# A change to a kernel

A Trainium2 kernel in Tile for eight cores. Each change is traced through the code before it is run; then its result is given, and at the end why.

## The reference

~~~python
import jax, jax.numpy as jnp
from jax import lax
import numpy as np
D_MODEL = 1024
BATCH = 1
SEQ = 1024
DEPTH = 1
D_MIX = D_MODEL
D_A = D_MIX // 2
D_B = D_MIX - D_A
HEAD_DIM = 64
N_GROUPS_A = D_A // HEAD_DIM
N_GROUPS_B = D_B // HEAD_DIM
K_SHORT = 3
K_CONFORMER = 31
K_FFN = 3
D_FF = 2816
D_IN = 3 * D_A + 2 * D_B
RMS_EPS = 1e-6
LN_EPS = 1e-5
kernel_name = "hybrid_shortconv_conformer_convffn_block"
def rmsnorm(x, g):
    xf = x.astype(jnp.float32)
    y = xf * lax.rsqrt(jnp.mean(xf * xf, axis=-1, keepdims=True) + RMS_EPS)
    return (y * g.astype(jnp.float32)).astype(x.dtype)
def layernorm(x, g, b):
    xf = x.astype(jnp.float32)
    mu = jnp.mean(xf, axis=-1, keepdims=True)
    var = jnp.mean(jnp.square(xf - mu), axis=-1, keepdims=True)
    y = (xf - mu) * lax.rsqrt(var + LN_EPS)
    return (y * g.astype(jnp.float32) + b.astype(jnp.float32)).astype(x.dtype)
def dwconv(x, w):
    k, c = w.shape
    rhs = w[:, None, :].astype(x.dtype)
    return lax.conv_general_dilated(
        x, rhs, window_strides=(1,), padding=[(k // 2, k // 2)],
        dimension_numbers=("NWC", "WIO", "NWC"), feature_group_count=c)
def setup_float32(seed: int = 0) -> dict:
    key = jax.random.key(0)
    ks = jax.random.split(key, 16)
    f32 = jnp.float32
    def nrm(k, shape, scale):
        return jax.random.normal(k, shape, f32) * scale
    return {
        "x": jax.random.normal(ks[0], (BATCH, SEQ, D_MODEL), f32),
        "norm_mix_g": 1.0 + nrm(ks[1], (DEPTH, D_MODEL), 0.05),
        "w_in": nrm(ks[2], (DEPTH, D_MODEL, D_IN), D_MODEL ** -0.5),
        "conv_a_w": nrm(ks[3], (DEPTH, K_SHORT, D_A), K_SHORT ** -0.5),
        "conv_b_w": nrm(ks[4], (DEPTH, K_CONFORMER, D_B), K_CONFORMER ** -0.5),
        "conv_b_b": nrm(ks[5], (DEPTH, D_B), 0.02),
        "ln_b_g": 1.0 + nrm(ks[6], (DEPTH, D_B), 0.05),
        "ln_b_b": nrm(ks[7], (DEPTH, D_B), 0.02),
        "w_out": nrm(ks[8], (DEPTH, D_MIX, D_MODEL), D_MIX ** -0.5),
        "norm_ffn_g": 1.0 + nrm(ks[9], (DEPTH, D_MODEL), 0.05),
        "w_gate": nrm(ks[10], (DEPTH, D_MODEL, D_FF), D_MODEL ** -0.5),
        "w_up": nrm(ks[11], (DEPTH, D_MODEL, D_FF), D_MODEL ** -0.5),
        "conv_ffn_w": nrm(ks[12], (DEPTH, K_FFN, D_FF), K_FFN ** -0.5),
        "w_down": nrm(ks[13], (DEPTH, D_FF, D_MODEL), D_FF ** -0.5),
        "norm_final_g": 1.0 + nrm(ks[14], (D_MODEL,), 0.05),
    }
def reference_float32(x, norm_mix_g, w_in, conv_a_w, conv_b_w, conv_b_b, ln_b_g, ln_b_b,
              w_out, norm_ffn_g, w_gate, w_up, conv_ffn_w, w_down, norm_final_g):
    for l in range(DEPTH):
        h = rmsnorm(x, norm_mix_g[l])
        z = jnp.einsum("bsd,de->bse", h, w_in[l])
        a_h, a_bg, a_cg, b_val, b_gate = jnp.split(
            z, [D_A, 2 * D_A, 3 * D_A, 3 * D_A + D_B], axis=-1)
        y_a = a_bg * dwconv(a_cg * a_h, conv_a_w[l])
        u = b_val * jax.nn.sigmoid(b_gate)
        u = dwconv(u, conv_b_w[l]) + conv_b_b[l].astype(u.dtype)
        y_b = jax.nn.silu(layernorm(u, ln_b_g[l], ln_b_b[l]))
        y = jnp.concatenate([y_a, y_b], axis=-1)
        x = x + jnp.einsum("bse,ed->bsd", y, w_out[l])
        h = rmsnorm(x, norm_ffn_g[l])
        g = dwconv(jnp.einsum("bsd,df->bsf", h, w_gate[l]), conv_ffn_w[l])
        v = jnp.einsum("bsd,df->bsf", h, w_up[l])
        x = x + jnp.einsum("bsf,fd->bsd", jax.nn.silu(g) * v, w_down[l])
    return rmsnorm(x, norm_final_g)
_drawn_inputs = setup_float32
def setup_float32(seed=0):
    import zlib
    import numpy as np
    out = dict(_drawn_inputs(seed))
    spreads = {}
    factors = {'conv_b_b': 4.19, 'ln_b_b': 7.642}
    for name, (base, spread) in spreads.items():
        noise = np.random.default_rng([zlib.crc32(name.encode()), seed]).standard_normal(out[name].shape)
        drawn = base * np.exp(spread * noise) if base else spread * noise
        out[name] = __import__('jax').numpy.asarray(drawn.astype(out[name].dtype))
    for name, factor in factors.items():
        out[name] = (out[name] * factor).astype(out[name].dtype)
    return out
def setup_inputs():
    return {k: jnp.asarray(v).astype(jnp.bfloat16) for k, v in setup_float32(0).items()}
def reference(**inputs):
    out = reference_float32(**{k: v.astype(jnp.float32) for k, v in inputs.items()})
    return jax.tree.map(lambda v: v.astype(jnp.bfloat16), out)
~~~

## The kernel

This version passes the check below.

~~~python
import numpy as np
import concourse.bass as bass
from concourse import mybir
from concourse.libnrt import (
    TRN2_NUM_CORES_PER_NODE as NODE,
    PhysicalAddress,
    get_dma_mask_from_physical,
    logical_to_physical_core_id,
)
from concourse.kernels.custom_comms.operand import DstId, remote_transfer
BF = mybir.dt.bfloat16
F32 = mybir.dt.float32
F32R = mybir.dt.float32r
ACT = mybir.ActivationFunctionType
ALU = mybir.AluOpType
S, D, DFF = 1024, 1024, 2816
HALO = 16
NT = 288
XP = 96
NB = 130
NF = 11
KD = D // 128
DQ = D // 4
NS = 6
NRAW = 4
def input_shard_spec():
    return {
        "conv_a_w": (None, None, "hbm"),
        "conv_b_w": (None, None, "hbm"),
        "conv_b_b": (None, "hbm"),
        "w_gate": (None, None, "hbm"),
        "w_up": (None, None, "hbm"),
        "conv_ffn_w": (None, None, "hbm"),
        "w_down": (None, "hbm", None),
    }
def _phys(arm, r):
    lg = arm.logical - arm.logical % 8 + r
    return logical_to_physical_core_id(lg, arm.node_id_4 & 1, trn_type="TRN2")
def _split_engines(src, dsts, per):
    taken, masks = 0, []
    for d in dsts:
        free = get_dma_mask_from_physical(src, d) & ~taken
        mine = [e for e in range(16) if free >> e & 1][:per]
        assert len(mine) == per
        m = sum(1 << e for e in mine)
        taken |= m
        masks.append(m)
    return masks
def kernel(tc, ins, outs):
    nc = tc.nc
    out = outs[0]
    PE, V, A, G, SP = nc.tensor, nc.vector, nc.scalar, nc.gpsimd, nc.sync
    ET = mybir.EngineType
    I = {k: v for k, v in ins.items()}
    with (
        tc.tile_pool(name="cst", bufs=1) as cst,
        tc.tile_pool(name="wts", bufs=1) as wts,
        tc.tile_pool(name="act", bufs=1) as act,
        tc.tile_pool(name="wrk", bufs=3) as wrk,
        tc.tile_pool(name="wrk2", bufs=2) as wrk2,
        tc.psum_pool(name="psb", bufs=8) as psb,
        tc.manual_schedule(engines={ET.SP, ET.PE, ET.Pool}),
    ):
        front = tc.manual_schedule(engines={ET.DVE, ET.Activation})
        front.__enter__()
        def bank(shape, dt=F32):
            return psb.tile(shape, dt, name="bank", tag="bank")
        xt = [act.tile([XP, D], BF, name=f"xt{j}", tag=f"xt{j}") for j in range(3)]
        xo = act.tile([65, 2, D], BF, name="xo")
        wi = {s: wts.tile([128, KD, 256], BF, name=f"wi{s}") for s in range(4)}
        wi[4] = act.tile([128, KD, 260], BF, name="wi4", tag="wi4")[:, :, 0:256]
        wo = wts.tile([128, 8, D], BF, name="wo")
        FC = [(0, 2), (2, 4), (4, 6), (6, 8), (8, 11)]
        wg = [wts.tile([128, KD, (b - a) * 128], BF, name=f"wg{a}") for a, b in FC]
        wu = [wts.tile([128, KD, (b - a) * 128], BF, name=f"wu{a}") for a, b in FC]
        wd = [wts.tile([128, (b - a), D], BF, name=f"wd{a}") for a, b in FC]
        NVB = 41
        vrG = cst.tile([8, 128], BF, name="vrG")
        vrA = cst.tile([8, 128], BF, name="vrA")
        vrB = cst.tile([NVB, 128], BF, name="vrB")
        cw = cst.tile([32, 256], BF, name="cw")
        gfin = cst.tile([128, DQ], BF, name="gfin")
        gf = cst.tile([128, KD], BF, name="gf")
        mask = cst.tile([128, NB], F32, name="mask")
        edge = np.zeros((128, 2), dtype="float32")
        edge[:, 1] = 1.0
        edge_d = nc.inline_tensor(edge, name="edge")
        A.preload_act_table_set("silu_and_others")
        wz = cst.tile([128, 512], BF, name="wz")
        V.memset(wz[:], 0.0)
        V.memset(xt[0][0:HALO, :], 0.0)
        idf = cst.tile([128, 128], F32, name="idf")
        G.memset(cw[:].bitcast(F32), 0.0)
        G.memset(idf[:], 1.0)
        G.affine_select(out=idf[:], in_=idf[:], pattern=[[-1, 128]], compare_op=ALU.is_equal,
                        fill=0.0, base=0, channel_multiplier=1)
        G.memset(xt[2][64:XP, :].bitcast(F32), 0.0)
        G.dma_start(out=cw[0:31, :], in_=I["conv_b_w"][0])
        G.memset(xo[0:1, 0, :].bitcast(F32), 0.0)
        G.memset(xo[64:65, 1, :].bitcast(F32), 0.0)
        G.dma_start(out=vrA[0:6, :], in_=I["conv_a_w"][0].rearrange("t (o n) -> (t o) n", n=128))
        G.dma_start(out=vrA[6:8, :], in_=I["conv_b_b"][0].rearrange("(o n) -> o n", n=128))
        G.dma_start(out=gf[:], in_=I["norm_ffn_g"][0].rearrange("(p k) -> p k", k=KD))
        idb = cst.tile([128, 128], BF, name="idb")
        V.tensor_copy(idb[:], idf[:])
        onf = cst.tile([128, 128], F32R, name="onf")
        V.memset(onf[:].bitcast(F32), 1.0)
        onb = cst.tile([128, 128], BF, name="onb")
        V.memset(onb[:], 1.0)
        onl = cst.tile([128, 128], BF, name="onl")
        V.memset(onl[:], 1.0 / 512)
        nhalf = cst.tile([128, 4], F32, name="nhalf")
        V.memset(nhalf[:], -0.5)
        V.memset(mask[:], 1.0)
        eps = cst.tile([128, 1], F32, name="eps")
        V.memset(eps[:], 1e-6)
        m32 = cst.tile([128, 32], F32, name="m32")
        V.tensor_reduce(m32[:], idf[:].rearrange("p (j c) -> p c j", c=32), mybir.AxisListType.X, ALU.add)
        w_in = I["w_in"][0].rearrange("(k p) (s h c) -> s h p k c", p=128, s=5, h=2)
        w_out = I["w_out"][0].rearrange("(b j p) d -> b p j d", b=4, p=128)
        x = I["x"][0]
        SEG_H, SEG_BG, SEG_CG, SEG_V, SEG_G = range(5)
        def rows(vec):
            return vec.rearrange("(o n) -> o n", n=128)
        def rows2(mat):
            return mat.rearrange("t (o n) -> (t o) n", n=128)
        for arm in tc.SwitchCoreId([ET.SP], n=NODE):
            r = arm.logical % 8
            q, h = r // 2, r % 2
            def load_x(j):
                lo = 256 * q - HALO + XP * j
                a, b = max(lo, 0), min(lo + XP, S)
                SP.dma_start(out=xt[j][a - lo:b - lo, :], in_=x[a:b, :])
            load_x(1)
            SP.dma_start(out=vrG[:], in_=rows(I["norm_mix_g"][0]))
            load_x(0)
            load_x(2)
            for k in range(0, KD, 4):
                SP.dma_start(out=wi[SEG_G][:, k:k + 4, :], in_=w_in[SEG_G, h][:, k:k + 4, :])
            SP.dma_start(out=wi[SEG_V][:], in_=w_in[SEG_V, h])
            for s in (SEG_H, SEG_CG, SEG_BG):
                SP.dma_start(out=wi[s][:], in_=w_in[s, h])
        LD = []
        def load_wo(b):
            LD.append(SP.dma_start(out=wo[:, 2 * b:2 * b + 2, :], in_=w_out[b]))
        load_wo(2)
        load_wo(3)
        for arm in tc.SwitchCoreId([ET.SP], n=NODE):
            r = arm.logical % 8
            b0 = 128 * r - 1
            for a in range(2):
                lo = b0 + 65 * a
                c, d = max(lo, 0), min(lo + 65, S)
                SP.dma_start(out=xo[c - lo:d - lo, a, :], in_=x[c:d, :])
            for n, t, c in ((0, 0, r > 0), (1, NB - 1, r < 7)):
                SP.dma_start(out=mask[:, t:t + 1], in_=edge_d[:, int(c):int(c) + 1])
        offB = {"lg": 0, "lb": 4, "cf0": 8, "cf1": 8 + NF, "cf2": 8 + 2 * NF}
        SP.dma_start(out=vrB[0:4, :], in_=rows(I["ln_b_g"][0]))
        SP.dma_start(out=vrB[4:8, :], in_=rows(I["ln_b_b"][0]))
        SP.dma_start(out=vrB[8:41, :], in_=rows2(I["conv_ffn_w"][0]))
        wgs = I["w_gate"][0].rearrange("(p k) c -> p k c", p=128)
        wus = I["w_up"][0].rearrange("(p k) c -> p k c", p=128)
        wds = I["w_down"][0].rearrange("(f p) d -> p f d", p=128)
        load_wo(0)
        load_wo(1)
        for c, (a, b) in enumerate(FC):
            LD.append(SP.dma_start(out=wg[c][:], in_=wgs[:, :, a * 128:b * 128]))
            LD.append(SP.dma_start(out=wu[c][:], in_=wus[:, :, a * 128:b * 128]))
        for c, (a, b) in enumerate(FC):
            LD.append(SP.dma_start(out=wd[c][:], in_=wds[:, a:b, :]))
        for s in range(4):
            SP.dma_start(out=gfin[32 * s:32 * s + 32, :],
                         in_=I["norm_final_g"][DQ * s:DQ * s + DQ].partition_broadcast(32))
        def after(later, earlier, why):
            tc.add_manual_dep(later.ins, earlier.ins.name,
                              mybir.DependencyInfo(mybir.DependencyClass.Sync, mybir.DependencyReason.DATA),
                              reason=why)
        def ordered(later, earlier, why):
            tc.add_manual_dep(later.ins, earlier.ins.name,
                              mybir.DependencyInfo(mybir.DependencyClass.NoSync, mybir.DependencyReason.DATA),
                              reason=why)
        mark = cst.tile([1, 4], F32, name="mark")
        def loads_after_send(n, i):
            after(LD[n], G.memset(mark[:, i:i + 1], 0.0), "the exchange goes first")
        CV = act.tile([128, 4, NB], BF, name="CV")
        YA = act.tile([128, 4, NB], BF, name="YA")
        HP = act.tile([128, KD, NB], BF, name="HP")
        DR = act.tile([128, 4, DQ], BF, name="DR")
        res = [act.tile([128, 8, DQ], BF, name=f"res{p}") for p in range(4)]
        own_mark = act.tile([128, 4, 16], BF, name="own_mark")
        with tc.collective(replica_groups=[list(range(8))],
                           shared_outs=[CV[:], YA[:], HP[:], DR[:], *(t[:] for t in res), own_mark[:]], sems=12) as cc:
            s_cv, s_ya, s_h = cc.sems[:3]
            s_d, s_f, s_sent = cc.sems[3:7], cc.sems[7:11], cc.sems[11]
            def warm(n, cols):
                pz = bank([128, cols])
                for _ in range(n):
                    PE.matmul(pz[:], wz[:, 0:128], wz[:, 0:cols], start=True, stop=True, skip_group_check=True)
            warm(4, 512)
            warm(1, 416)
            def columns(src, n, name, copy=V.tensor_copy):
                pv = bank([128, n], BF)
                PE.transpose(pv[:], src[:], idb[:n, :n])
                v = cst.tile([128, n], F32, name=name)
                copy(v[:], pv[:])
                return v
            xT = act.tile([128, KD, NT], BF, name="xT", tag="xT")
            ssq = act.tile([XP, 3], F32, name="ssq")
            junk = act.tile([128, D], BF, name="junk", tag="junk")
            vG = columns(vrG, 8, "vG")
            def x_tile(n, j):
                pt = bank([128, KD, XP], BF)
                for k in range(KD):
                    PE.transpose(pt[:, k, :], xt[j][:, k * 128:(k + 1) * 128], idb[:XP, :XP])
                for k in range(0, KD, 4):
                    V.tensor_tensor(xT[:, k:k + 4, XP * j:XP * (j + 1)], pt[:, k:k + 4, :],
                                    vG[:, k:k + 4].unsqueeze(2).to_broadcast([128, 4, XP]), ALU.mult)
                A.activation(junk[:XP, :], xt[j][:], ACT.Square, accum_out=ssq[:, n:n + 1])
            ms = act.tile([XP, 3], F32, name="ms")
            rs = act.tile([XP, 3], F32, name="rs")
            def x_rstd(a, b):
                G.tensor_scalar(ms[:, a:b], ssq[:, a:b], 1.0 / D, 1e-6, ALU.mult, ALU.add)
                G.tensor_tensor(rs[:, a:b], ms[:, a:b], nhalf[:XP, a:b], ALU.pow)
            def proj(seg, i, lo=0, hi=NT, mid=None, at=3, p=None, xs=None, ks=range(KD)):
                p = p or bank([128, NT])
                for k in ks:
                    PE.matmul(p[:, lo:hi], wi[seg][:, k, 128 * i:128 * (i + 1)],
                              xs[:, k, lo - 14:hi - 14] if xs else xT[:, k, lo:hi],
                              start=(k == 0), stop=(k == KD - 1), skip_group_check=True)
                    if mid and k == at:
                        mid()
                return p
            XT2 = 2 * XP
            x_tile(0, 1)
            x_tile(1, 0)
            x_rstd(0, 2)
            warm(1, 440)
            x_tile(2, 2)
            x_rstd(2, 3)
            pw = bank([128, 8, 8])
            for g in range(8):
                for s in range(4):
                    PE.matmul(pw[32 * s:32 * s + 32, g, :], cw[:, 32 * g:32 * g + 32],
                              idb[0:32, s:s + 29:4], start=True, stop=True,
                              tile_position=(0, 32 * s), skip_group_check=True)
            R = act.tile([128, NT], F32, name="R")
            dgs = {j: act.tile([XP, XP], F32R, name=f"dgx{j}") for j in range(3)}
            def x_diag(n, j):
                A.activation(dgs[j][:], idf[:XP, :XP], ACT.Copy, scale=rs[:, n:n + 1])
            x_diag(0, 1)
            x_diag(1, 0)
            wst = cst.tile([128, 64], F32, name="wst")
            A.copy(wst[:], pw[:].rearrange("p g k -> p (g k)"))
            x_diag(2, 2)
            pg0 = proj(SEG_G, 0, 0, XT2, ks=range(4))
            pg1 = proj(SEG_G, 1, 0, XT2, ks=range(4))
            proj(SEG_G, 0, 0, XT2, p=pg0, ks=range(4, KD))
            proj(SEG_G, 1, 0, XT2, p=pg1, ks=range(4, KD))
            pr = bank([128, XT2])
            for j in (1, 0):
                PE.matmul(pr[:, XP * j:XP * (j + 1)], onf[:XP, :], dgs[j][:], start=True, stop=True)
            V.tensor_copy(R[:, :XT2], pr[:])
            proj(SEG_G, 0, XT2, NT, p=pg0)
            proj(SEG_G, 1, XT2, NT, p=pg1)
            pr = bank([128, XP])
            PE.matmul(pr[:], onf[:XP, :], dgs[2][:], start=True, stop=True)
            W4 = cst.tile([128, 64, 32], BF, name="W4")
            def taps(i):
                G.tensor_tensor(W4[:, 32 * i:32 * i + 32, :],
                                wst[:, 32 * i:32 * i + 32].unsqueeze(2).to_broadcast([128, 32, 32]),
                                m32[:].unsqueeze(1).to_broadcast([128, 32, 32]), ALU.mult)
            taps(0)
            NW = 286
            u4 = act.tile([128, 8, NW], BF, name="u4", tag="u4")
            Yt = act.tile([128, 4, 258], BF, name="Yt")
            R2 = act.tile([128, NT], F32, name="R2")
            U = [act.tile([128, NT + 4], BF, name=f"u{i}") for i in range(2)]
            gts = [act.tile([128, NT], BF, name=f"gt{i}") for i in range(2)]
            def gate_in(i, pg, a, b):
                V.tensor_tensor(gts[i][:, a:b], pg[:, a:b], R[:, a:b], ALU.mult)
            def gate(i):
                th = wrk2.tile([128, NT], BF, name="th")
                A.activation(th[:], gts[i][:], ACT.Tanh, scale=0.5)
                return th
            def half_gate(th):
                w = wrk2.tile([128, NT], F32, name="w")
                V.scalar_tensor_tensor(w[:], th[:], 1.0, R[:], ALU.add, ALU.mult)
                return w
            def gated(i, w, pv_):
                V.scalar_tensor_tensor(U[i][:, :NT], pv_[:], 0.5, w[:], ALU.mult, ALU.mult)
            def replicate(i):
                for g in range(4):
                    pu = bank([128, NW])
                    for s in range(4):
                        PE.matmul(pu[32 * s:32 * s + 32, :], idb[:, 32 * g:32 * g + 32], U[i][:, s:s + NW],
                                  start=True, stop=True, tile_position=(0, 32 * s), skip_group_check=True)
                    if g % 2 == 0:
                        A.copy(u4[:, 4 * i + g, :], pu[:])
                    else:
                        V.tensor_copy(u4[:, 4 * i + g, :], pu[:])
            def conv_b(i, vA):
                pc = bank([128, 258])
                for k in range(8):
                    for g in range(4):
                        PE.matmul(pc[32 * g:32 * g + 32, :], W4[:, (4 * i + g) * 8 + k, :],
                                  u4[:, 4 * i + g, 4 * k:4 * k + 258], start=(k == 0), stop=(k == 7),
                                  tile_position=(0, 32 * g), skip_group_check=True)
                A.activation(Yt[:, 2 + i, :], pc[:], ACT.Identity, bias=vA[:, 6 + i:7 + i])
            def pair_send(idx, dst, sem):
                for arm in tc.SwitchCoreId([ET.Pool], n=NODE):
                    r = arm.logical % 8
                    h = r % 2
                    me, pa = _phys(arm, r), _phys(arm, r ^ 1)
                    masks = _split_engines(me, [me, me, pa, pa], 4)
                    tr = []
                    for t, (m, d) in enumerate(zip(masks, (me, me, pa, pa))):
                        a = PhysicalAddress.from_phys(d)
                        blk = h if t < 2 else 1 - h
                        j = t % 2
                        tr.append(remote_transfer(
                            dst_ids=[DstId(rid=a.rid, pnc=a.pnc)], dma_engine_mask=m, remote_sem=sem.sem,
                            src=Yt[:, idx + j, 128 * blk:128 * blk + NB],
                            dst=dst[:, 2 * h + j, :]))
                    cc.remote_dma_fused(tr)
                cc.wait_inc(sem, 16, acquire=[dst[:]])
            def a_h(ph):
                hh = wrk2.tile([128, 260], F32, name="hh")
                V.tensor_tensor(hh[:], ph[:, 14:274], R2[:, 14:274], ALU.mult)
                return hh
            def a_ch(pc, hh):
                ch = wrk2.tile([128, 260], BF, name="ch")
                V.tensor_tensor(ch[:], pc[:, 14:274], hh[:], ALU.mult)
                return ch
            def a_c1(i, ch):
                c1 = wrk2.tile([128, 258], F32, name="c1", tag="cx")
                A.activation(c1[:], ch[:, 0:258], ACT.Copy, scale=vA[:, 0 + i:1 + i])
                return c1
            def a_c2(i, ch, c1):
                c2 = wrk2.tile([128, 258], F32, name="c2")
                V.scalar_tensor_tensor(c2[:], ch[:, 1:259], vA[:, 2 + i:3 + i], c1[:], ALU.mult, ALU.add)
                return c2
            def a_c3(i, ch, c2):
                c3 = wrk2.tile([128, 258], F32, name="c3", tag="cx")
                V.scalar_tensor_tensor(c3[:], ch[:, 2:260], vA[:, 4 + i:5 + i], c2[:], ALU.mult, ALU.add)
                return c3
            def a_y(i, pb, c4):
                V.tensor_tensor(Yt[:, i, :], pb[:, 15:273], c4[:], ALU.mult)
            def col_sums(pc, src, ch):
                for a in range(2):
                    for j in range(ch):
                        PE.matmul(pc[:, a:a + 1], src[:, j, 2 * a:2 * a + 128], onb[:, 0:1],
                                  start=(j == 0), stop=(j == ch - 1), skip_group_check=True)
            def to_all(rc, nm):
                pb = bank([128, NB])
                dg = act.tile([128, NB], F32R, name=f"dg_{nm}")
                V.tensor_scalar_mul(dg[:, 0:128], idf[:], rc[:, 0:1])
                A.activation(dg[:, 128:NB], idf[:, 126:128], ACT.Copy, scale=rc[:, 1:2])
                def mm():
                    PE.matmul(pb[:], onf[:], dg[:], start=True, stop=True, skip_group_check=True)
                return pb, mm
            gate_in(0, pg0, 0, XT2)
            gate_in(1, pg1, 0, XT2)
            V.tensor_copy(R[:, XT2:], pr[:])
            gate_in(0, pg0, XT2, NT)
            th0 = gate(0)
            gate_in(1, pg1, XT2, NT)
            th1 = gate(1)
            for i in range(2):
                G.memset(U[i][:, NT:], 0.0)
            G.tensor_tensor(R2[:], R[:], R[:], ALU.mult)
            xp = [act.tile([65, KD, 128], BF, name=f"xp{a}", tag=f"xt{a}") for a in range(2)]
            w0, w1 = half_gate(th0), half_gate(th1)
            gated(0, w0, proj(SEG_V, 0))
            gated(1, w1, proj(SEG_V, 1))
            taps(1)
            ph0 = proj(SEG_H, 0, 14, 274, ks=range(3))
            replicate(0)
            replicate(1)
            vA = columns(vrA, 8, "vA")
            xN = act.tile([128, KD, 260], BF, name="xN", tag="wi4")
            for k in range(0, KD, 4):
                V.tensor_tensor(xN[:, k:k + 4, :], xT[:, k:k + 4, 14:274],
                                R[:, 14:274].unsqueeze(1).to_broadcast([128, 4, 260]), ALU.mult)
            conv_b(0, vA)
            conv_b(1, vA)
            pair_send(2, CV, s_cv)
            loads_after_send(2, 0)
            G.tensor_copy(xp[0][:], xo[:, 0].rearrange("p (c k) -> p k c", k=KD))
            proj(SEG_H, 0, 14, 274, p=ph0, ks=range(3, KD))
            hh0 = a_h(ph0)
            pcg0 = proj(SEG_CG, 0, 14, 274)
            pst = bank([128, NB])
            for j in range(4):
                PE.matmul(pst[:], onl[:], CV[:, j, :], start=(j == 0), stop=(j == 3), skip_group_check=True)
            cen = act.tile([128, 4, NB], BF, name="cen")
            sq = act.tile([128, 4, NB], BF, name="sq")
            for j in range(0, 4, 2):
                V.tensor_tensor(cen[:, j:j + 2, :], CV[:, j:j + 2, :],
                                pst[:].unsqueeze(1).to_broadcast([128, 2, NB]), ALU.subtract)
                A.activation(sq[:, j:j + 2, :], cen[:, j:j + 2, :], ACT.Square)
            ch0 = a_ch(pcg0, hh0)
            V.tensor_copy(xp[1][:], xo[:, 1].rearrange("p (c k) -> p k c", k=KD))
            c1_0 = a_c1(0, ch0)
            ph1 = proj(SEG_H, 1, 14, 274, xs=xN)
            hh1 = wrk2.tile([128, 260], F32, name="hh")
            A.copy(hh1[:], ph1[:, 14:274])
            pcl = bank([128, 2])
            ve = act.tile([128, 2], F32, name="ve")
            rcl = act.tile([128, 2], F32, name="rcl")
            def ln_stats():
                col_sums(pcl, sq, 4)
                V.tensor_scalar(ve[:], pcl[:], 1.0 / 512, 1e-5, ALU.mult, ALU.add)
                G.tensor_tensor(rcl[:], ve[:], nhalf[:, 0:2], ALU.pow)
            pcg1 = proj(SEG_CG, 1, 14, 274, ln_stats, 4, xs=xN)
            ct_0 = wrk2.tile([128, 258], F32, name="ct", tag="w")
            A.activation(ct_0[:], ch0[:, 2:260], ACT.Copy, scale=vA[:, 4:5])
            vB = columns(vrB, NVB, "vB", A.copy)
            c2_0 = a_c2(0, ch0, c1_0)
            ch1 = a_ch(pcg1, hh1)
            pb0 = proj(SEG_BG, 0, 15, 273, xs=xN)
            c3_0 = wrk2.tile([128, 258], F32, name="c3", tag="cx")
            G.tensor_tensor(c3_0[:], c2_0[:], ct_0[:], ALU.add)
            lr, lr_mm = to_all(rcl, "ln")
            c1_1 = a_c1(1, ch1)
            c2_1 = a_c2(1, ch1, c1_1)
            pb1 = proj(SEG_BG, 1, 15, 273, lr_mm, 1, xs=xN)
            nrm = act.tile([128, 4, NB], BF, name="nrm")
            for j in range(0, 4, 2):
                V.tensor_tensor(nrm[:, j:j + 2, :], cen[:, j:j + 2, :],
                                lr[:].unsqueeze(1).to_broadcast([128, 2, NB]), ALU.mult)
            c3_1 = a_c3(1, ch1, c2_1)
            a_y(0, pb0, c3_0)
            a_y(1, pb1, c3_1)
            pair_send(0, YA, s_ya)
            loads_after_send(6, 1)
            def colB(name, i):
                return vB[:, offB[name] + i:offB[name] + i + 1]
            DT = [(0, 3), (3, 5), (5, 7), (7, 8)]
            XM = [bank([128, b - a, NB]) for a, b in DT]
            def xm(dt):
                b = next(n for n, (a, e) in enumerate(DT) if a <= dt < e)
                return XM[b][:, dt - DT[b][0], :]
            wov = wo[:].rearrange("p b (c k) -> p b k c", k=KD)
            for dt in range(8):
                for a in range(2):
                    PE.matmul(xm(dt)[:, 65 * a:65 * a + 65], xp[a][:, dt, :], idb[:65, :65],
                              start=(a == 0 and any(dt == first for first, _ in DT)), stop=False, skip_group_check=True)
            YB = act.tile([128, 4, NB], BF, name="YB")
            for j in range(4):
                A.activation(YB[:, j, :], nrm[:, j, :], ACT.Silu, bias=colB("lb", j), scale=colB("lg", j))
                for dt in range(8):
                    PE.matmul(xm(dt), wov[:, 4 + j, dt, :], YB[:, j, :], start=False, stop=False,
                              skip_group_check=True)
            hT = act.tile([128, KD, NB], BF, name="hT")
            hs = act.tile([128, KD, NB], BF, name="hs", tag="hs")
            xr = act.tile([128, KD, 128], F32, name="xr", tag="u4")
            for b, (a, e) in enumerate(DT):
                for j in range(4):
                    for dt in range(a, e):
                        PE.matmul(xm(dt), wov[:, j, dt, :], YA[:, j, :], start=False,
                                  stop=(j == 3), skip_group_check=True)
                V.tensor_tensor(hT[:, a:e, :], XM[b][:],
                                gf[:, a:e].unsqueeze(2).to_broadcast([128, e - a, NB]), ALU.mult)
                A.activation(hs[:, a:e, :], XM[b][:], ACT.Square)
            for b, (a, e) in enumerate(DT):
                A.copy(xr[:, a:e, :], XM[b][:, :, 1:129])
            ST = [act.tile([128, NF, 128], BF, name=f"st{b}") for b in range(2)]
            RF = act.tile([128, NB], F32, name="RF")
            def chunk(f):
                c = min(f // 2, 4)
                return c, (f - FC[c][0]) * 128
            hN = act.tile([128, KD, NB], BF, name="hN")
            def unit_mm(blk, f, mid=None):
                H = HP if blk else hT if f < NRAW else hN
                c, fo = chunk(f)
                p = bank([128, NB + 128])
                if blk == f == 0:
                    for a, b in ((0, KD - 1), (KD - 1, KD)):
                        for k in range(a, b):
                            PE.matmul(p[:, :NB], wg[c][:, k, fo:fo + 128], H[:, k, :], start=(k == 0), stop=False,
                                      skip_group_check=True)
                        for k in range(a, b):
                            PE.matmul(p[:, NB:], wu[c][:, k, fo:fo + 128], H[:, k, 1:129], start=False, stop=(b == KD),
                                      skip_group_check=True)
                    return p
                for k in range(KD):
                    PE.matmul(p[:, :NB], wg[c][:, k, fo:fo + 128], H[:, k, :], start=(k == 0), stop=(k == KD - 1),
                              skip_group_check=True)
                if mid:
                    mid()
                for k in range(KD):
                    PE.matmul(p[:, NB:], wu[c][:, k, fo:fo + 128], H[:, k, 1:129], start=(k == 0),
                              stop=(k == KD - 1), skip_group_check=True)
                return p
            def unit_el(blk, f, p):
                raw = blk == 0 and f < NRAW
                if raw:
                    gs = wrk.tile([128, NB], BF, name="gs")
                    V.tensor_tensor(gs[:], p[:, :NB], RF[:], ALU.mult)
                else:
                    gs = p
                t1 = wrk.tile([128, 128], F32, name="t1")
                A.activation(t1[:], gs[:, 1:129], ACT.Copy, scale=colB("cf1", f))
                t2 = wrk.tile([128, 128], F32, name="t2")
                V.scalar_tensor_tensor(t2[:], gs[:, 0:128], colB("cf0", f), t1[:], ALU.mult, ALU.add)
                t3 = wrk.tile([128, 128], F32, name="t3")
                V.scalar_tensor_tensor(t3[:], gs[:, 2:130], colB("cf2", f), t2[:], ALU.mult, ALU.add)
                si = wrk.tile([128, 128], BF, name="si")
                last = A.activation(si[:], t3[:], ACT.Silu)
                if raw:
                    sr = wrk.tile([128, 128], BF, name="sr")
                    G.tensor_tensor(sr[:], si[:], RF[:, 1:129], ALU.mult)
                    si = sr
                return last, V.tensor_tensor(ST[blk][:, f, :], p[:, NB:], si[:], ALU.mult)
            UN = [(0, f) for f in range(NS)] + [(1, f) for f in range(NS)]
            UN += [(0, f) for f in range(NS, NF)] + [(1, f) for f in range(NS, NF)]
            pend = [unit_mm(0, 0)]
            pcf = bank([128, 2])
            col_sums(pcf, hs, KD)
            vf = act.tile([128, 2], F32, name="vf")
            V.tensor_scalar(vf[:], pcf[:], 1.0 / D, 1e-6, ALU.mult, ALU.add)
            rcf = act.tile([128, 2], F32, name="rcf")
            G.tensor_tensor(rcf[:], vf[:], nhalf[:, 0:2], ALU.pow)
            pend.append(unit_mm(0, 1))
            rf, rf_mm = to_all(rcf, "ffn")
            pend.append(unit_mm(0, 2, rf_mm))
            V.tensor_tensor(RF[:], rf[:], mask[:], ALU.mult)
            V.tensor_tensor(hN[:, 3:8, :], hT[:, 3:8, :], RF[:].unsqueeze(1).to_broadcast([128, 5, NB]), ALU.mult)
            G.tensor_tensor(hN[:, 0:3, :], hT[:, 0:3, :], RF[:].unsqueeze(1).to_broadcast([128, 3, NB]), ALU.mult)
            pend.append(unit_mm(0, 3))
            front.__exit__(None, None, None)
            XR = act.tile([128, 4, DQ], F32, name="XR", tag="xT")
            def residual(p):
                return V.transpose(XR[:, p, :].rearrange("q (c k) -> q k c", k=KD), xr[:, :, 32 * p:32 * p + 32])
            def send_to_partner(dst, src, sem):
                for arm in tc.SwitchCoreId([ET.Pool], n=NODE):
                    r = arm.logical % 8
                    me, pp = _phys(arm, r), _phys(arm, r ^ 1)
                    a = PhysicalAddress.from_phys(pp)
                    (m,) = _split_engines(me, [pp], 16)
                    cc.remote_dma(dst, src, remote_sem=sem, pid=a.pnc, routing_id=a.rid, dma_engine_mask=m)
            send_to_partner(HP[:], hN[:], s_h)
            cc.wait_inc(s_h, 16, acquire=[HP[:]])
            loads_after_send(10, 2)
            for n, (blk, f) in enumerate(UN):
                if n >= 4:
                    pend.append(unit_mm(blk, f))
                if n >= 4:
                    _, prod = unit_el(*UN[n - 4], pend[n - 4])
                if n in (12, 14, 16, 18):
                    ordered(residual((n - 12) // 2), prod, "the units go first")
            for n in range(len(UN) - 4, len(UN)):
                last, _ = unit_el(*UN[n], pend[n])
            tab = A.preload_act_table_set("sqrt_and_others")
            ordered(tab, last, "the last SiLU uses the other table")
            dp = act.tile([128, 4, DQ], BF, name="dp", tag="junk")
            def down(e, blk, p, fa, fb, end=True):
                t0 = 32 * p
                for f in range(fa, fb):
                    c, fo = chunk(f)
                    for s in range(4):
                        PE.matmul(e[32 * s:32 * s + 32, :], ST[blk][:, f, t0:t0 + 32],
                                  wd[c][:, fo // 128, DQ * s:DQ * s + DQ], start=(f == 0),
                                  stop=(end and f == NF - 1), tile_position=(0, 32 * s), skip_group_check=True)
            def partner(p, e=None):
                if e is None:
                    e = bank([128, DQ])
                    down(e, 1, p, 0, 8)
                down(e, 1, p, 8, NF)
                A.copy(dp[:, p, :], e[:])
                send_to_partner(DR[:, p, :], dp[:, p, :], s_d[p])
            BR = act.tile([128, 2, DQ], BF, name="BR", tag="hs")
            def received(p):
                cc.wait_inc(s_d[p], 16, acquire=[DR[:, p, :]])
                G.tensor_tensor(BR[:, p - 2, :] if p > 1 else XR[:, p, :], XR[:, p, :], DR[:, p, :], ALU.add)
            fs = act.tile([128, 4], F32, name="fs")
            E = [bank([128, DQ]) for _ in range(4)]
            def own(p, fa, fb):
                down(E[p], 0, p, fa, fb, p < 2)
            def add_received(p):
                for s in range(4):
                    PE.matmul(E[p][32 * s:32 * s + 32, :], idb[:, 32 * s:32 * s + 32], BR[:, p - 2, :], start=False,
                              stop=True, tile_position=(0, 32 * s), skip_group_check=True)
            def total(p):
                el = E[p]
                if p < 2:
                    el = wrk2.tile([128, DQ], F32, name="el")
                    V.tensor_tensor(el[:], E[p][:], XR[:, p, :], ALU.add)
                jk = wrk2.tile([128, DQ], BF, name="jk")
                A.activation(jk[:], el[:], ACT.Square, accum_out=fs[:, p:p + 1])
                return el
            def finish(p, el):
                pq = bank([128, 1])
                for s in range(4):
                    PE.matmul(pq[32 * s:32 * s + 32, :], m32[:], fs[:, p:p + 1], start=True, stop=True,
                              tile_position=(0, 32 * s), skip_group_check=True)
                eg = wrk2.tile([128, DQ], BF, name="eg")
                V.tensor_tensor(eg[:], el[:], gfin[:], ALU.mult)
                fe = wrk2.tile([128, 1], F32, name="fe")
                A.activation(fe[:], pq[:], ACT.Sqrt, scale=1.0 / D, bias=eps[:])
                fr = wrk2.tile([128, 1], F32, name="fr")
                V.reciprocal(fr[:], fe[:])
                V.tensor_scalar_mul(res[p][:, 0, :], eg[:], fr[:])
                for arm in tc.SwitchCoreId([ET.Pool], n=NODE):
                    r = arm.logical % 8
                    me, zz = _phys(arm, r), _phys(arm, 0)
                    a = PhysicalAddress.from_phys(zz)
                    (m,) = _split_engines(me, [zz], 8)
                    dst, src = ((own_mark[:, p, :], onb[:, 0:16]) if r == 0
                                else (res[p][:, r, :], res[p][:, 0, :]))
                    cc.remote_dma(dst, src, remote_sem=s_f[p], pid=a.pnc, routing_id=a.rid, dma_engine_mask=m,
                                  local_sem=s_sent)
                    cc.wait_inc(s_sent, 8, acquire_for_writing=[src], block_collective=p == 3)
                    if r == 0:
                        cc.wait_inc(s_f[p], 64, acquire=[res[p][:], own_mark[:, p, :]])
            e01 = [bank([128, DQ]) for _ in range(2)]
            for p in range(2):
                down(e01[p], 1, p, 0, 8)
            for p in range(2):
                partner(p, e01[p])
            partner(2)
            received(0)
            received(1)
            own(0, 0, NF)
            el0 = total(0)
            received(2)
            own(1, 0, NF)
            el1 = total(1)
            finish(0, el0)
            partner(3)
            finish(1, el1)
            received(3)
            own(2, 0, 5)
            own(2, 5, 9)
            add_received(2)
            own(2, 9, NF)
            el2 = total(2)
            own(3, 0, 5)
            finish(2, el2)
            own(3, 5, 9)
            add_received(3)
            own(3, 9, NF)
            finish(3, total(3))
            ov = out[0].rearrange("(r v t) (s c) -> v s t r c", v=4, t=32, c=DQ)
            for arm in tc.SwitchCoreId([ET.SP], n=NODE):
                if arm.logical % 8 == 0:
                    for p in range(4):
                        for s in range(4):
                            SP.dma_start(out=ov[p, s], in_=res[p][32 * s:32 * s + 32, :])
~~~

## The check

Each version is built for the chip and then run in the instruction-level simulator with its race detector on. The run must end, and the outputs must be finite and agree with the reference within bounds. A version can fail by a data race, a semaphore race, a deadlock, NaN or inf, wrong values, a read of memory that it has not written, or a refusal by the build. The simulator fills memory that was never written with NaN and refuses most reads of bytes that still belong to an earlier tile. Tile gives a tile its slot at its first write; tiles of one tag take their slots in the order in which the code first writes them, while other ready work may be reordered; a deadlock over slots is found when the kernel is built. The race detector takes semaphore waits and drains, with what follows from them, as order. Queue order serves between TensorE's matmuls and transposes, except in the row-tile case below; on another engine it does not order a compute instruction's write after an earlier compute instruction's read, whatever the distance. It also counts as data races, when nothing orders them, two engines on one PSUM bank and 32-partition quadrant, reads included; two matmuls from different row tiles of one tiling mode into one bank and quadrant; and two Pool instructions in which different Q7 cores both read or both write the same 16 partitions, the cores being counted from each operand's start partition. A wait on an engine's compute instruction covers its earlier compute instructions. Most reads of SBUF or PSUM bytes last written under another tensor's name are refused, padding included.

## Change 1, to the kernel above

~~~diff
--- before.py
+++ after.py
@@ -554,36 +554,33 @@
             tab = A.preload_act_table_set("sqrt_and_others")
             ordered(tab, last, "the last SiLU uses the other table")
             dp = act.tile([128, 4, DQ], BF, name="dp", tag="junk")
-            def down(e, blk, p, fa, fb, end=True):
+            def down(e, blk, p, fa, fb, fresh=True):
                 t0 = 32 * p
                 for f in range(fa, fb):
                     c, fo = chunk(f)
                     for s in range(4):
                         PE.matmul(e[32 * s:32 * s + 32, :], ST[blk][:, f, t0:t0 + 32],
-                                  wd[c][:, fo // 128, DQ * s:DQ * s + DQ], start=(f == 0),
-                                  stop=(end and f == NF - 1), tile_position=(0, 32 * s), skip_group_check=True)
-            def partner(p, e=None):
-                if e is None:
-                    e = bank([128, DQ])
+                                  wd[c][:, fo // 128, DQ * s:DQ * s + DQ], start=(fresh and f == 0),
+                                  stop=(f == NF - 1), tile_position=(0, 32 * s), skip_group_check=True)
+            def partner(p, e):
+                if p > 1:
                     down(e, 1, p, 0, 8)
                 down(e, 1, p, 8, NF)
                 A.copy(dp[:, p, :], e[:])
                 send_to_partner(DR[:, p, :], dp[:, p, :], s_d[p])
-            BR = act.tile([128, 2, DQ], BF, name="BR", tag="hs")
+            fs = act.tile([128, 4], F32, name="fs")
+            PB = [bank([128, DQ]) for _ in range(4)]
+            E = [bank([128, DQ]), *PB[:3]]
             def received(p):
                 cc.wait_inc(s_d[p], 16, acquire=[DR[:, p, :]])
-                G.tensor_tensor(BR[:, p - 2, :] if p > 1 else XR[:, p, :], XR[:, p, :], DR[:, p, :], ALU.add)
-            fs = act.tile([128, 4], F32, name="fs")
-            E = [bank([128, DQ]) for _ in range(4)]
+            def begin(p):
+                received(p)
+                V.tensor_tensor(E[p][:] if p else XR[:, 0, :], XR[:, p, :], DR[:, p, :], ALU.add)
             def own(p, fa, fb):
-                down(E[p], 0, p, fa, fb, p < 2)
-            def add_received(p):
-                for s in range(4):
-                    PE.matmul(E[p][32 * s:32 * s + 32, :], idb[:, 32 * s:32 * s + 32], BR[:, p - 2, :], start=False,
-                              stop=True, tile_position=(0, 32 * s), skip_group_check=True)
+                down(E[p], 0, p, fa, fb, p == 0)
             def total(p):
                 el = E[p]
-                if p < 2:
+                if p == 0:
                     el = wrk2.tile([128, DQ], F32, name="el")
                     V.tensor_tensor(el[:], E[p][:], XR[:, p, :], ALU.add)
                 jk = wrk2.tile([128, DQ], BF, name="jk")
@@ -613,34 +610,31 @@
                     cc.wait_inc(s_sent, 8, acquire_for_writing=[src], block_collective=p == 3)
                     if r == 0:
                         cc.wait_inc(s_f[p], 64, acquire=[res[p][:], own_mark[:, p, :]])
-            e01 = [bank([128, DQ]) for _ in range(2)]
+            tail = tc.manual_schedule(engines={ET.DVE, ET.Activation})
+            tail.__enter__()
             for p in range(2):
-                down(e01[p], 1, p, 0, 8)
-            for p in range(2):
-                partner(p, e01[p])
-            partner(2)
-            received(0)
-            received(1)
+                down(PB[p], 1, p, 0, 8)
+            for p in range(3):
+                partner(p, PB[p])
+            begin(0)
             own(0, 0, NF)
             el0 = total(0)
-            received(2)
+            begin(1)
+            partner(3, PB[3])
+            finish(0, el0)
+            begin(2)
             own(1, 0, NF)
+            begin(3)
             el1 = total(1)
-            finish(0, el0)
-            partner(3)
+            own(2, 0, 5)
             finish(1, el1)
-            received(3)
-            own(2, 0, 5)
-            own(2, 5, 9)
-            add_received(2)
-            own(2, 9, NF)
+            own(2, 5, NF)
             el2 = total(2)
             own(3, 0, 5)
             finish(2, el2)
-            own(3, 5, 9)
-            add_received(3)
-            own(3, 9, NF)
+            own(3, 5, NF)
             finish(3, total(3))
+            tail.__exit__(None, None, None)
             ov = out[0].rearrange("(r v t) (s c) -> v s t r c", v=4, t=32, c=DQ)
             for arm in tc.SwitchCoreId([ET.SP], n=NODE):
                 if arm.logical % 8 == 0:
~~~

### Trace

1. The hunks in diff order.
 - `down`: `end` becomes `fresh`; `start=(fresh and f == 0)`, `stop=(f == NF - 1)`.
 - `partner(p, e)` no longer makes its own bank; it computes f 0..7 itself only for `p > 1`.
 - `BR` (tag "hs") and `add_received` go. `PB` is four banks; `E = [bank, PB[0], PB[1], PB[2]]`.
 - `received` only waits on `s_d[p]`. `begin(p)` adds XR and DR on DVE, into `XR[:, 0, :]` for p = 0 and into PSUM `E[p]` for p = 1..3.
 - `total` adds XR only for p = 0.
 - The tail gets a manual schedule of DVE and Activation, with a new order of `begin`, `partner(3)`, `finish` and `own`.

2. `partner` and `down` over f. For p = 0, 1, `down(PB[p], 1, p, 0, 8)` runs f 0..7 with start at f = 0, then `down(e, 1, p, 8, NF)` runs f 8, 9, 10. For p = 2, 3 the `if p > 1` branch runs 0..7 first. Each of the four PB banks therefore gets 11 terms in each of its four quadrants. `PB[3]` is used once, as a partner bank only.

3. The seed in PSUM. `own(1, 0, NF)` calls `down(E[1], 0, 1, 0, 11, False)`, so no matmul has start. Will they add to the DVE seed or overwrite it? The Trainium skill's PSUM page says that engine writes leave the written-bits alone, and that a matmul without the first flag adds where the bit is set and overwrites where it is clear. It warns that a non-zero seed is safe only if the bits are known. `E[1]` is `PB[0]`: its f = 0 matmuls cleared the bank's bits in quadrant 32s and set columns 0..255, for s = 0..3, and f 1..10 set them again. The DVE add writes columns 0..255 of all 128 partitions. Every bit under the seed is set, so all of f 0..10 add.

4. Can something clear these bits between? Between `partner(0)` and `own(1)` the start matmuls go to `PB[1]`, `PB[2]`, `E[0]`, `PB[3]` and `pq`. `PB[0]` keeps its slot until its last access, in `finish(1)`, so none of them shares its bank. `E[2]` is `PB[1]` and `E[3]` is `PB[2]`; the `pq` of p = 0 and 1 are start matmuls in banks of their own. The bits stay set.

5. `E[0]` is a new bank: `own(0, 0, NF)` passes `p == 0`, so f = 0 starts. Its seed is kept apart: `begin(0)` forms XR + DR in `XR[:, 0, :]` and `total(0)` adds that into `el`. The sum is own + XR + DR, once each. For p = 1..3 the seed holds XR + DR and `total` uses `E[p]` directly, so XR is counted once there too.

6. Is the partner's partial sum read before the seed destroys it? `A.copy(dp[:, p, :], e[:])` for p = 0, 1, 2 is traced before `begin(p + 1)`. Both name the same tile, so Tile tracks the write after the read and emits the wait. The first matmul of `own(p)` then depends on the DVE write of the same tile; DVE and PE on this bank are serialised. A mistaken index would show here: `begin(3)` overwrites `PB[2]`, whose copy is in `partner(2)`, already issued.

7. DR's reader moved from Pool to DVE. The removed Pool add had followed the wait on its own queue. Now `cc.wait_inc(s_d[p], 16, acquire=[DR[:, p, :]])` precedes `V.tensor_tensor(... DR[:, p, :] ...)` on another engine. The same form carries `CV` from the Pool wait in `pair_send` into `V.tensor_tensor(cen..., CV...)`; acquire makes the wait a writer of the range, and Tile gives DVE a semaphore. Each slice of DR is written once by the partner.

8. Operand rules. `begin(p)` for p > 0: inputs fp32 XR and bf16 DR in SBUF, output fp32 in PSUM, starting at partition 0. Four-byte writes to PSUM are legal for VectorE. `eg` takes `el` from PSUM and `gfin` from SBUF, so only one PSUM input. For p = 1..3 the Square in `total` and `eg` read one bank on ACT and DVE; Tile serialises any same-bank pair of engines within a tile. XR in place for p = 0 has equal addresses and dtype, so no partial overlap.

9. Who writes XR before `begin`? `residual(p)` for p = 0..3 at n = 12, 14, 16, 18, on DVE into tag "xT"; full [128, 256] slices through the transpose. Tile tracks the same-engine read after write. Removing `BR` only shrinks use of tag "hs".

10. PSUM slots, tag "bank", 8. First writes in PE order: PB0, PB1, PB2, E0, PB3, then pq0..pq3. At `PB[0]` the last units 18..21 may hold four slots; four others are free for PB0, PB1, PB2 and E0. PB3 takes one freed when `unit_el` of unit 18 ends, which depends on nothing in the tail. With pq the maximum live is 5. `PB[0]` must be released by nobody. wrk2's `jk`, `eg`, `fe`, `fr` have two slots and third users follow `finish(0)`.

11. Could the fixed queues cross? PE: PB0..2, own 0, PB3, pq0, own 1, own 2 (0..4), pq1, rest. ACT: dp0, dp1, dp2, Square 0, dp3, Sqrt 0, Square 1, Sqrt 1. DVE: add 0, el0, add 1, finish 0's three, add 2, add 3, finish 1's. Pool: send 0, 1, 2, wait s_d0, wait s_d1, send 3, send res 0, wait s_d2, wait s_d3, send res 1. dp3 needs Square 0, hence el0, hence s_d0: an earlier Pool wait. Add 2 needs the s_d2 wait, after res 0's send, whose DVE multiply precedes add 2. own 1 needs add 1 (s_d1 only). Each edge points to an earlier item of the one trace order, so no cycle.

12. Across cores: waits on s_d0 and s_d1 follow sends 0..2, which need no peer's tail data. Core 0 waits `s_f[0]` at 64 only after its send 3; other cores' `finish(0)` needs s_d0, s_d1 only. Core 1's waits on s_d2 and s_d3 are met by sends core 0 made earlier. `s_sent` keeps its order p = 0..3, 8 each. No counter gains an increment.

13. The table load `tab` is unpinned but ordered after the last SiLU; dp0's copy needs all of ST[1], so every SiLU precedes the tail's ACT work.

14. No fault was met. The riskiest access is the non-zero DVE seed under start-free matmuls in `E[1..3]`; it is closed by `E = [bank([128, DQ]), *PB[:3]]` with the start at f = 0 of the block-1 sums, which leaves every needed bit set. The leftover risk is the builder's view of the second manual block. The forecast is a pass.

Verdict before the run: it passes the check (chance of passing: 86 in 100).

### Result

The version passed the check.

## Why change 1 passed

A near version gave wrong values:

~~~text
AssertionError: relative error 6.206446e-01 > 2e-2
assert 0.6206446298475471 < 0.02
~~~

From that version to this one:

~~~diff
--- before.py
+++ after.py
@@ -563,7 +563,6 @@
                                   wd[c][:, fo // 128, DQ * s:DQ * s + DQ], start=(fresh and f == 0),
                                   stop=(f == NF - 1), tile_position=(0, 32 * s), skip_group_check=True)
-            def partner(p, e=None):
-                if e is None:
-                    e = bank([128, DQ])
+            def partner(p, e):
+                if p > 1:
                     down(e, 1, p, 0, 8)
                 down(e, 1, p, 8, NF)
@@ -571,20 +570,18 @@
                 send_to_partner(DR[:, p, :], dp[:, p, :], s_d[p])
             fs = act.tile([128, 4], F32, name="fs")
-            E = [bank([128, DQ]) for _ in range(4)]
+            PB = [bank([128, DQ]) for _ in range(4)]
+            E = [bank([128, DQ]), *PB[:3]]
             def received(p):
                 cc.wait_inc(s_d[p], 16, acquire=[DR[:, p, :]])
             def begin(p):
-                if p == 0:
-                    return V.tensor_copy(E[0][:], XR[:, 0, :])
                 received(p)
-                V.tensor_tensor(E[p][:], XR[:, p, :], DR[:, p, :], ALU.add)
+                V.tensor_tensor(E[p][:] if p else XR[:, 0, :], XR[:, p, :], DR[:, p, :], ALU.add)
             def own(p, fa, fb):
-                down(E[p], 0, p, fa, fb, False)
+                down(E[p], 0, p, fa, fb, p == 0)
             def total(p):
                 el = E[p]
                 if p == 0:
-                    received(0)
                     el = wrk2.tile([128, DQ], F32, name="el")
-                    V.tensor_tensor(el[:], E[p][:], DR[:, p, :], ALU.add)
+                    V.tensor_tensor(el[:], E[p][:], XR[:, p, :], ALU.add)
                 jk = wrk2.tile([128, DQ], BF, name="jk")
                 A.activation(jk[:], el[:], ACT.Square, accum_out=fs[:, p:p + 1])
@@ -616,15 +613,13 @@
             tail = tc.manual_schedule(engines={ET.DVE, ET.Activation})
             tail.__enter__()
-            e01 = [bank([128, DQ]) for _ in range(2)]
             for p in range(2):
-                down(e01[p], 1, p, 0, 8)
+                down(PB[p], 1, p, 0, 8)
+            for p in range(3):
+                partner(p, PB[p])
             begin(0)
-            for p in range(2):
-                partner(p, e01[p])
-            partner(2)
-            begin(1)
             own(0, 0, NF)
             el0 = total(0)
-            partner(3)
+            begin(1)
+            partner(3, PB[3])
             finish(0, el0)
             begin(2)
~~~

The change seeds three sums from DVE: `V.tensor_tensor(E[p][:] if p else XR[:, 0, :], ...)` puts XR + DR into PSUM, and `own` then adds 11 terms with no start. The Trainium skill's PSUM page decides it: DVE writes do not touch the written-bits, and a start-free matmul adds where the bit is set and overwrites where it is clear. `E = [bank([128, DQ]), *PB[:3]]` keeps this right. Each seeded bank has just held a block-1 sum whose start at f = 0 wrote columns 0 to 255 in all four quadrants. `E[0]`, a new bank, starts normally through `p == 0`.

The near version took `E = [bank([128, DQ]) for _ in range(4)]` and passed `False` for every p, so the bits were whatever the slot's last user left. Likely users are the unit banks: `unit_mm` starts columns 0 to 129, then starts `p[:, NB:]`, which clears the bank's bits and sets only columns 130 to 257. A seed there is overwritten in 130 of 256 columns. Those sums lose XR + DR (XR alone for p = 0), finite but wrong, which fits the relative error 6.206446e-01. The message does not name the banks.

On a chip. No chip run of this version is shown, and a pass in the simulator leaves that open.

The trace in hindsight. The forecast was right; step 3 decided it, with step 4.

Step 4, "Between `partner(0)` and `own(1)` the start matmuls go to `PB[1]`": its start comes before `partner(0)`; the set is `PB[2]`, `E[0]`, `PB[3]` and the first `pq`.

Steps 7, 11 and 12 treat "the wait on its own queue", "wait s_d0" and "Core 0 waits `s_f[0]` at 64 only after its send 3" as Pool waits. `wait_inc` by default only declares a count and holds no engine; later users of the acquired bytes wait. Only p == 3's `s_sent` wait blocks.

Step 10, "must be released by nobody": `PB[0]` is released after its last access, in `finish(1)`, as step 4 says.

Step 13, "so every SiLU precedes": ST[1] covers 11 of 22; `own(0)`, needing ST[0], orders the rest before Sqrt 0.

The pass settles step 14's doubt about the second manual block.

To carry over. When a VectorE seed in PSUM is followed by matmuls without start, find the last start matmul or transpose of 1- or 2-byte elements (which clears the bits and sets none) in that bank and quadrant and check that the matmuls from there on set the bit of every seeded column. A recycled bank used by two started groups on the same quadrants, one after the other, keeps only the bits of the second group's columns set.
